# A change to a kernel

A Trainium2 kernel in Tile. Each change is traced through the code before it is run; then its result is given, and at the end why.

## The inputs

From the reference program:

~~~python
D_MODEL = 1024
BATCH = 1
SEQ = 512
DEPTH = 1
GRID_W = 64
CTX_LEN = 256
N_HEADS = 8
HEAD_DIM = 128
D_GDN = N_HEADS * HEAD_DIM
CONV_K = 5
GDN_CHUNK = 64
SGU_GROUPS = 8
SGU_GROUP_DIM = 128
D_SGU = SGU_GROUPS * SGU_GROUP_DIM
SGU_CHUNK = 128
ROWS_PER_CHUNK = SGU_CHUNK // GRID_W
N_EXPERT_GROUPS = 4
EXPERTS_PER_GROUP = 8
N_EXPERTS = N_EXPERT_GROUPS * EXPERTS_PER_GROUP
TOP_K = 2
D_EXPERT = 256
N_MOD = 6
EPS = 1e-6
COL_BETA = 3 * D_GDN
COL_A = COL_BETA + 2 * N_HEADS
COL_Z = COL_A + 2 * N_HEADS
COL_U = COL_Z + D_GDN
COL_V = COL_U + D_SGU
COL_GATE = COL_V + D_SGU
D_IN = COL_GATE + 2 * D_MODEL
kernel_name = 'hybrid_gdn_sgu_hmoe_dit_block'
~~~

The reference program's inputs, by name, type and shape:

~~~text
x: float32 [1, 512, 1024]
c: float32 [1, 1024]
ctx: float32 [1, 256, 1024]
c_ctx: float32 [1024]
ada_w: float32 [1, 1024, 6144]
ada_b: float32 [1, 6144]
norm_mix_g: float32 [1, 1024]
w_in: float32 [1, 1024, 8224]
conv_w: float32 [1, 5, 3072]
a_log: float32 [1, 2, 8]
dt_bias: float32 [1, 2, 8]
gdn_norm_g: float32 [1, 128]
sgu_ln_g: float32 [1, 1024]
sgu_ln_b: float32 [1, 1024]
sgu_w: float32 [1, 8, 128, 128]
sgu_b: float32 [1, 8, 128]
w_branch_a: float32 [1, 1024, 1024]
w_branch_b: float32 [1, 1024, 1024]
w_out: float32 [1, 1024, 1024]
norm_ffn_g: float32 [1, 1024]
router_group_w: float32 [1, 1024, 4]
router_group_b: float32 [1, 4]
router_expert_w: float32 [1, 1024, 32]
router_expert_b: float32 [1, 32]
expert_w1: float32 [1, 32, 1024, 256]
expert_w3: float32 [1, 32, 1024, 256]
expert_w2: float32 [1, 32, 256, 1024]
final_norm_g: float32 [1024]
~~~

## The kernel

This version passes the check below. Parts that the changes do not touch are left out, as marked.

~~~python
from contextlib import ExitStack
import numpy as np
import concourse.bass as bass
import concourse.tile as tile
from concourse import bass_utils, mybir
from concourse import bacc as _bacc
from concourse._compat import with_exitstack
F32 = mybir.dt.float32
F32R = mybir.dt.float32r
I32 = mybir.dt.int32
U32 = mybir.dt.uint32
AF = mybir.ActivationFunctionType
ALU = mybir.AluOpType
PSUM = bass.MemoryType.PSUM
DRAM = bass.MemoryType.DRAM
MUL, ADD, SUB = ALU.mult, ALU.add, ALU.subtract
D = 1024
KT = 8
T = 512
TC = 256
H = 8
NP = 4
NCC, NLC = 2, 4
# ... lines 24 to 30 stand in the diff
YROWS = BASE + 64 * NL
EPS = 1e-6
TZ, TU, TV, TG = 24, 32, 40, 48
def bc(ap, axis, n):
    shape = list(ap.shape)
    idx = [slice(None)] * len(shape)
    idx.insert(axis, None)
    shape.insert(axis, n)
    return ap[tuple(idx)].to_broadcast(shape)
class K:
    def __init__(self, ctx, tc, I, O):
        self.ctx, self.tc, self.nc, self.I, self.O = ctx, tc, tc.nc, I, O
        self.q = 0
        self.chain, self.cpos, self.pace_of = [], 0, 4
    def pool(self, name, bufs=1, space=None, es=None):
        kw = {} if space is None else {"space": space}
        return (es or self.ctx).enter_context(self.tc.tile_pool(name=name, bufs=bufs, **kw))
    def mm3(self, ps, wh, wl, xh, xl, kts=KT, first=True, last=True):
        mm = lambda *a, **k: self.pace(self.nc.tensor.matmul(*a, **k))
        for kt in range(kts):
            mm(ps, wh(kt), xh(kt), start=first and kt == 0, stop=False)
            mm(ps, wh(kt), xl(kt), start=False, stop=False)
            mm(ps, wl(kt), xh(kt), start=False, stop=last and kt == kts - 1)
    ER, ER2, EY, HB = 8, 8, 3, 2
    PIECES, XL = ((0, 32), (32, 48), (48, 64), (64, 96), (96, 128)), (3,)
    PACE, LAG, LEAD = (4, 4, 4, 4), 2, (180, 120, 60, 60)
    def after(self, op, first):
        self.tc.add_manual_dep(op.ins, first.ins.name, mybir.DependencyInfo(mybir.DependencyClass.NoSync, mybir.DependencyReason.DATA),
                               reason="order")
    def pace(self, mm):
        g = int(self.cpos // self.pace_of) - self.LAG
        self.cpos += 1
        if 0 <= g < len(self.chain):
            self.tc.add_manual_dep(mm.ins, self.chain[g].name,
                                   mybir.DependencyInfo(mybir.DependencyClass.NoSync, mybir.DependencyReason.DATA),
                                   reason="scan first")
        return mm
# ... lines 68 to 91 left out
    def split(self, hi, lo, src, lo_eng=None):
        nc = self.nc
        a = nc.scalar.copy(hi, src)
        b = (lo_eng or nc.vector).tensor_tensor(lo, src, hi.bitcast(F32), op=SUB)
# ... lines 96 to 103 left out
    def ada_end(self, r, ps, pool):
        nc = self.nc
        sb = pool.tile([128, 512], F32, tag="stage", bufs=2, name="ada_sb")
        self.ada_op = nc.scalar.copy(sb, ps)
# ... lines 108 to 150 left out
        es = ExitStack()
# ... lines 152 to 187 left out
    def wtile(self, src, n=128):
# ... lines 189 to 191 left out
        nc.sync.dma_start(raw, src)
        self.q += 1
        ops = self.split(wh, wl, raw, nc.gpsimd if self.q % 3 == 0 else nc.vector)
        if self.q <= 2:
            for op, first in zip(ops, self.first[self.q - 1]):
                self.after(op, first)
# ... lines 198 to 204 left out
    def gates(self):
        nc, c = self.nc, self.c
        es = ExitStack()
# ... lines 208 to 214 left out
        nc.scalar.copy(raw[:, :TC], pc[0:48])
        nc.scalar.copy(raw[:, TC:], px[0:48])
# ... lines 217 to 222 left out
        nc.vector.tensor_tensor(by_n(a), cols(0), bc(self.dtb, 1, NCH), op=ADD)
# ... lines 224 to 250 left out
        nc.vector.tensor_tensor(g, sp, bc(na, 2, NCH), op=MUL)
# ... lines 252 to 275 left out
        for i, t in enumerate((Gf, flat(eG))):
# ... lines 277 to 280 left out
            nc.scalar.copy(rs, pr)
            nc.sync.dma_start(self.rowsd[i].rearrange("k m t -> m k t"), rs)
        es.close()
    def rows(self, i, k, q, m0):
        return bc(self.rowsd[i, k, NM * q + m0:NM * q + NM].rearrange("m t -> (m t)"), 0, 128)
# ... lines 286 to 296 left out
    def pair_front(self, q):
# ... lines 298 to 305 left out
        for d in range(2):
            nc.gpsimd.tensor_tensor(gr[:, d], gr[:, d], bc(self.G[:, d, q], 2, 128), op=SUB)
        E = gr[:, 1]
        nc.vector.tensor_tensor(E, gr[:, 0], gr[:, 1], op=ALU.min)
        nc.scalar.activation(E, E, AF.Exp)
        for kind, base in (("k", 8), ("v", 16), ("q", 0)):
            t = by_head({"k": kT, "q": qT, "v": vt}[kind])
            for h in range(2):
                ct = base + 2 * q + h
                w = self.wtile(self.I["win"][ct])
# ... lines 316 to 326 left out
            if kind == "k":
                X, n1, cf = self.k_side(P, q, kT, gr, E)
            if kind == "v":
                for g in range(0, NM, 4):
# ... lines 331 to 333 left out
                    nc.vector.tensor_tensor(vt[:, g:g + 4], pt, bc(n1[:, g:g + 4], 2, 128), op=MUL)
        Tm = self.inverse(q, gr[:, 0], X)
# ... lines 336 to 358 left out
        nc.gpsimd.tensor_tensor(S[:, 1], S[:, 0], bc(self.mdn, 1, NML), op=MUL)
        nc.gpsimd.tensor_tensor(S[:, 0], S[:, 0], bc(self.mup, 1, NML), op=MUL)
        return dict(q=q, kT=kT, qd=qd, ktok=ktok, vtok=vt, T=Tm, S=S, cq=cq, cf=cf, st=[None, None])
    def k_side(self, P, q, kT, gr, E):
# ... lines 363 to 376 left out
        nc.vector.tensor_tensor(cf[:, 0], bq, bc(ss, 1, 2), op=MUL)
        nc.gpsimd.tensor_tensor(cf[:, 1], self.bdec[:, :, q], bc(ss, 1, 2), op=MUL)
# ... lines 379 to 391 left out
    def subst(self, L):
# ... lines 393 to 395 left out
        X = self.xp.tile([112, 32, 32], F32, tag="X", name="X")
        XT = self.xp.tile([112, 32, 32], F32, tag="XT", name="XT")
        nc.gpsimd.memset(X[32:64], 0.0)
        for d in range(2):
            for sub in range(2):
                for b in range(2):
                    p0 = 24 * sub + 12 * b
                    r0 = 64 * b + 32 * sub
                    dst = X[64 + p0:64 + p0 + 12] if d else XT[p0:p0 + 12]
                    nc.sync.dma_start(dst, ld[r0:r0 + 32, :, r0:r0 + 32].rearrange("r n c -> n r c"))
        nc.scalar.copy(X[0:48], XT[0:48].rearrange("p r c -> p c r"))
        nc.gpsimd.affine_select(out=X, in_=X, compare_op=ALU.is_gt, fill=0.0, base=0,
                                pattern=[[1, 32], [-1, 32]], channel_multiplier=0)
        for j in range(1, 31):
# ... lines 410 to 412 left out
            nc.vector.tensor_tensor(tv, bc(X[:, j + 1:, j], 2, j), bc(X[:, j, :j], 1, m), op=MUL)
            nc.vector.tensor_tensor(X[:, j + 1:, :j], X[:, j + 1:, :j], tv, op=ADD)
        nc.gpsimd.memset(X.rearrange("p r c -> p (r c)")[:, 0:1024:33], 1.0)
        XT = self.xp.tile([112, 32, 32], F32, tag="XT", name="XT2")
        nc.scalar.copy(XT, X.rearrange("p r c -> p c r"))
        td = self.dp.tile([2, 112, 32, 32], F32, tag="Td", bufs=2, name="Td")
        nc.sync.dma_start(td[0], X)
        nc.sync.dma_start(td[1], XT)
        return td
    def inverse(self, q, L, td):
        nc = self.nc
        U = self.Tm[q % 2]
# ... lines 425 to 433 left out
        for b in range(2):
            for d in range(2):
                for sub in range(2):
                    nc.sync.dma_start(U[band(sub, b), d, :, band(sub, b)], blk(1 - d, d, sub, b))
# ... lines 438 to 449 left out
        nc.scalar.copy(Q, pq)
        pu = self.ps.tile([128, NM, 32], F32, tag="ms", bufs=2, name="pun")
        for n in range(NM):
            for b in range(2):
                for d in range(2):
                    i, o = band(1 - d, b), band(d, b)
                    nc.tensor.matmul(pu[o, n, :], Q[i, n, :], U[i, d, n, i], start=True, stop=True,
                                     tile_position=(i.start, o.start))
        put = self.ps.tile([128, NM, 32], F32, tag="ms", bufs=2, name="put")
        for n in range(NM):
            for d in range(2):
                i = band(1 - d, d)
                nc.tensor.matmul(put[i, n, :], U[i, d, n, i], Q[i, n, :], start=True, stop=True,
                                 tile_position=(i.start, i.start))
        for b in range(2):
            for d in range(2):
                o = band(d, b)
                nc.vector.tensor_copy(U[o, d, :, band(1 - d, b)], pu[o])
        for d in range(2):
            i = band(1 - d, d)
            nc.scalar.copy(AT[i, :, c32(d)], put[i])
        Q = self.xp.tile([128, NM, 64], F32, tag="X", name="Q64")
        for n0, nn in ((0, 8), (8, 4)):
# ... lines 473 to 478 left out
            nc.scalar.copy(Q[:, n0:n0 + nn], pq[:, :nn])
        for n0, nn in ((0, 8), (8, 4)):
            pu = self.ps.tile([128, 8, 64], F32, tag="ms", bufs=2, name="puh")
            for j in range(nn):
                for d in range(2):
                    i, o = half(1 - d), half(d)
                    nc.tensor.matmul(pu[o, j, :], Q[i, n0 + j, :], U[i, d, n0 + j, i], start=True, stop=True,
                                     tile_position=(i.start, o.start))
            for d in range(2):
                o = half(d)
                nc.vector.tensor_copy(U[o, d, n0:n0 + nn, half(1 - d)], pu[o, :nn])
        return U
    def scan_step(self, c, step, d):
# ... lines 492 to 496 left out
        lat, last = n >= NCC, step == NCH - 1
# ... lines 498 to 504 left out
        else:
            if not last:
                dec = P.tile([128, 2, 128], F32, tag=f"dec{d}", name="dec")
                nc.gpsimd.tensor_tensor(dec, st, bc(self.gl[:, d, q, ms[0]:ms[1] + 1], 2, 128), op=MUL)
            for h, m in enumerate(ms):
                i = nc.tensor.matmul(pk[:, h], c["kT"][:, m, :], st[:, h, :], start=True, stop=True)
            hops.append(i.ins)
            R = P.tile([128, 2, 128], F32, tag=f"R{d}", name="R")
            for h, m in enumerate(ms):
                nc.vector.scalar_tensor_tensor(R[:, h], pk[:, h], self.neG[:, d, q, m:m + 1], c["vtok"][:, m, :], op0=MUL, op1=ADD)
        for h, m in enumerate(ms):
            i = nc.tensor.matmul(pv[:, h], c["T"][:, d, m, :], R[:, h], start=True, stop=True)
        hops.append(i.ins)
        ns = None
        if not last:
            vd = P.tile([128, 2, 128], F32, tag=f"vd{d}", name="vd")
            for h, m in enumerate(ms):
                nc.scalar.activation(vd[:, h], pv[:, h], AF.Copy, scale=c["cf"][:, 1, d, m:m + 1])
            for h, m in enumerate(ms):
                i = nc.tensor.matmul(pk[:, h], c["ktok"][:, m, :], vd[:, h], start=True, stop=True)
            hops.append(i.ins)
# ... lines 526 to 530 left out
        if lat:
            j = n - NCC
            vn = P.tile([128, 2, 128], F32, tag=f"vn{d}", name="vn")
            for h, m in enumerate(ms):
                nc.scalar.activation(vn[:, h], pv[:, h], AF.Copy, scale=c["cf"][:, 0, d, m:m + 1])
            if d == 0:
                c["po"], c["end"] = self.psc.tile([128, 2, 2, 128], F32, tag="po", name="po"), None
            po = c["po"][:, d]
            for h in range(2):
                m = 2 * j + h
                i = nc.tensor.matmul(po[:, h], c["qd"][:, d, m, :], st[:, h, :], start=True, stop=False)
                if c["end"]:
                    self.after(i, c["end"])
                c["end"] = nc.tensor.matmul(po[:, h], c["S"][:, d, m, :], vn[:, h], start=False, stop=True)
            o = c["o"][:, 2 * j:2 * j + 2, :]
            if step - NCC < NLC // 2:
                nc.scalar.copy(o, po)
# ... lines 548 to 558 left out
    def pair_out(self, c):
# ... lines 560 to 573 left out
        nc.gpsimd.tensor_tensor(o, o, bc(r, 2, 128), op=MUL)
# ... lines 575 to 585 left out
    def fill(self, n=1):
        for _ in range(n):
            if self.fills:
                self.fills.pop(0)()
    def col_tile(self, tile_i, dst, func, scale=1.0):
        nc = self.nc
        w = self.wtile(self.I["win"][tile_i])
# ... lines 593 to 596 left out
        if dst is not None:
            d = nc.sync.dma_start(dst, t)
            for _ in range(2):
                if self.zero:
                    self.after(self.zero.pop(0)(), d)
# ... lines 602 to 608 left out
    def sgu(self, bp, mp):
# ... lines 610 to 616 left out
        nc.scalar.dma_start(t2, bc(I["bs"], 0, 128))
# ... lines 618 to 623 left out
        for j in range(8):
# ... lines 625 to 629 left out
            nc.scalar.copy(v[:, j], pt)
# ... lines 631 to 646 left out
        for g in range(8):
# ... lines 648 to 653 left out
            nc.vector.scalar_tensor_tensor(t.rearrange("p (n q) -> p n q", n=4), pm, lng[:, g:g + 1],
                                           bc(t2[:, g, :], 1, 4), op0=MUL, op1=ADD)
# ... lines 656 to 658 left out
    def load_split(self, srcs, pool):
# ... lines 660 to 662 left out
        for k, src in enumerate(srcs):
            y = pool.tile([128, T], F32, tag="yl", bufs=2, name="yl")
            nc.scalar.dma_start(y, src)
# ... lines 666 to 676 left out
    def col_row(self, name, col, pool, rpool=None):
# ... lines 678 to 681 left out
        nc.scalar.copy(sb, pt)
        d = self.dp.tile([8, 128], F32, name=name + "d")
        nc.sync.dma_start(d, sb)
        row = (rpool or pool).tile([128, D], F32, name=name)
        nc.sync.dma_start(row, bc(d.rearrange("k p -> (k p)"), 0, 128))
        return row
# ... lines 688 to 697 left out
    def tail_rows(self, pool):
# ... lines 699 to 709 left out
        nc.scalar.dma_start(br, bc(I["br"], 0, 128))
        w3 = pool.tile([128, KT, 36], F32, name="w3")
        nc.gpsimd.tensor_tensor(w3, wr, bc(self.mods[1][:, 0, 8:16], 2, 36), op=MUL)
        nc.gpsimd.tensor_tensor(wr, wr, bc(sc, 2, 36), op=MUL)
# ... lines 714 to 718 left out
    def tail_mix(self, RM, R3):
        nc, I, c = self.nc, self.I, self.c
        es = ExitStack()
# ... lines 722 to 725 left out
        self.m5 = self.col_row("m5r", self.mods[2][:, 0, 8:16], op, self.ep)
        lg = self.ep.tile([128, 4, 36], F32, name="lg")
# ... lines 728 to 734 left out
        self.load_parts(self.ER)
        for n in range(4):
            x1 = xs[n] if n < 3 else load(n)
            for h in range(2):
                po = (psq if n % 2 else self.ps).tile([128, 512], F32, tag="wx", bufs=2, name="pwo")
                ts = slice(128 * n, 128 * n + 128)
                cs = slice(512 * h, 512 * h + 512)
                self.mm3(po, lambda kt: mhi[:, kt, ts], lambda kt: mlo[:, kt, ts],
                         lambda kt: wo[kt][0][:, cs], lambda kt: wo[kt][1][:, cs])
                nc.vector.tensor_tensor(po, po, m2[:, cs], op=MUL)
                nc.vector.tensor_tensor(x1[:, cs], x1[:, cs], po, op=ADD)
            nc.scalar.dma_start(self.x1d[128 * n:128 * n + 128], x1)
            xT = op.tile([128, KT, 128], F32, tag="xT", bufs=1, name="xT")
            for g in range(2):
                pt = self.ps.tile([128, 4, 128], F32, tag="ms", bufs=2, name="pht")
                for j in range(4):
                    k = 4 * g + j
                    nc.tensor.transpose(pt[:, j, :], x1[:, 128 * k:128 * k + 128], self.ident)
                if g:
                    nc.vector.tensor_copy(xT[:, 4 * g:4 * g + 4, :], pt)
                else:
                    nc.scalar.copy(xT[:, 4 * g:4 * g + 4, :], pt)
            pl = self.ps.tile([128, 36], F32, tag="ms", bufs=2, name="plg")
            for kt in range(KT):
                nc.tensor.matmul(pl, xT[:, kt, :], wr[:, kt, :], start=kt == 0, stop=kt == KT - 1)
            ss = op.tile([128, 2], F32, tag="ss2", bufs=2, name="ss2")
            sq = psq.tile([128, D], F32, tag="sq", bufs=1, name="sqx")
            nc.scalar.activation(sq, x1, AF.Square, accum_out=ss[:, 0:1])
            self.norm = nc.scalar.activation(ss[:, 1:2], ss[:, 0:1], AF.Sqrt, scale=1.0 / D, bias=self.eps[:, 0:1])
            nc.vector.reciprocal(ss[:, 1:2], ss[:, 1:2])
            nc.vector.scalar_tensor_tensor(lg[:, n, :], pl, ss[:, 1:2], br, op0=MUL, op1=ADD)
            nc.gpsimd.tensor_tensor(x1, x1, m4, op=MUL)
            nc.vector.scalar_tensor_tensor(x1, x1, ss[:, 1:2], m3, op0=MUL, op1=ADD)
            nc.sync.dma_start(h2d[128 * n:128 * n + 128], x1)
        self.h2d = h2d
        es.close()
        RM.close()
        self.xs = self.pool("xs")
        self.eh = self.pool("eh")
        self.er2 = self.pool("er2")
# ... lines 775 to 781 stand in the diff
        self.iot = lambda t, pat, base=0: nc.gpsimd.iota(t, pattern=pat, base=base, channel_multiplier=0,
                                                         allow_small_or_imprecise_dtypes=True)
        self.w8 = ep.tile([128, 8], F32, name="w8")
        self.iot(self.w8, [[-1, 8]], 8)
        self.we = ep.tile([128, 32], F32, name="we")
# ... lines 787 to 794 stand in the diff
        self.iot(self.row, [[1, 128]])
    def first_max(self, p, w, tag, out=None):
        nc, rp = self.nc, self.ep
        n = p.shape[-1]
        mx = rp.tile([128, 4], F32, name=tag + "m")
        nc.vector.tensor_reduce(mx, p, axis=mybir.AxisListType.X, op=ALU.max)
        eq = rp.tile([128, 4, n], F32, name=tag + "e")
        nc.vector.tensor_tensor(eq, p, bc(mx, 2, n), op=ALU.is_equal)
        nc.vector.tensor_tensor(eq, eq, bc(w, 1, 4), op=MUL)
        if out is None:
            out = rp.tile([128, 4], F32, name=tag + "i")
        nc.vector.tensor_reduce(out, eq, axis=mybir.AxisListType.X, op=ALU.max)
        return mx, out, eq
    def route(self, lg):
        nc, c = self.nc, self.c
        es = ExitStack()
        with self.tc.using_default_side("right"):
            rp = self.rp = self.pool("rp", es=es)
        self.psm = self.pool("psm2", space=PSUM)
        X = mybir.AxisListType.X
        BF = mybir.dt.bfloat16
        iot, w8, we, thr, row = self.iot, self.w8, self.we, self.thr, self.row
        ap = self.ep
        gl, le = lg[:, :, 0:4], lg[:, :, 4:36].rearrange("p n (g e) -> p n g e", g=4)
        gm, gi, geq = self.first_max(gl, w8[:, 4:8], "g")
        nc.vector.tensor_tensor(geq, geq, bc(gi, 2, 4), op=ALU.is_equal)
        t4 = ap.tile([128, 4, 4, 8], F32, name="t4")
        nc.vector.tensor_tensor(t4, le, bc(geq, 3, 8), op=MUL)
        li = ap.tile([128, 4, 8], F32, name="li")
        nc.vector.tensor_reduce(li, t4.rearrange("p n g e -> p n e g"), axis=X, op=ADD)
        ei = ap.tile([128, 2, 4], F32, name="ei")
        l1, i1, eq = self.first_max(li, w8, "a", ei[:, 0])
        nc.vector.tensor_tensor(eq, eq, bc(i1, 2, 8), op=ALU.is_equal)
        nc.vector.scalar_tensor_tensor(li, eq, -3.0e38, li, op0=MUL, op1=ADD)
        l2, _, _ = self.first_max(li, w8, "b", ei[:, 1])
        nc.vector.scalar_tensor_tensor(ei, bc(gi, 1, 2), 8.0, ei, op0=MUL, op1=ADD)
        e8 = ei.rearrange("p k n -> p (k n)")
        OH = ap.tile([128, 8, 32], BF, name="OH")
        nc.vector.tensor_tensor(OH, bc(we, 1, 8), bc(e8, 2, 32), op=ALU.is_equal)
        LT = ap.tile([128, 8, 32], BF, name="LT")
        nc.vector.tensor_tensor(LT, bc(e8, 2, 32), bc(we, 1, 8), op=ALU.is_gt)
        pr = self.ps.tile([128, 4, 32], F32, tag="ms", bufs=2, name="prk")
        for n in range(4):
            ops = [(self.onesb if j < n else self.lt, OH[:, 4 * k + j]) for k in range(2) for j in range(n + 1)]
            ops += [(self.onesb, LT[:, i]) for i in range(8)]
            for i, (a, b) in enumerate(ops):
                nc.tensor.matmul(pr[:, n, :], a, b, start=i == 0, stop=i == len(ops) - 1)
        slot = rp.tile([128, 2, 4, 32], F32, name="slot")
        nc.vector.tensor_tensor(slot, OH.rearrange("p (k n) e -> p k n e", k=2), bc(pr, 1, 2), op=MUL)
        pos = rp.tile([128, 2, 4], F32, name="pos")
        nc.vector.tensor_reduce(pos, slot, axis=X, op=ADD)
        pc = self.ps.tile([128, 2, 32], F32, tag="ms", bufs=2, name="pct")
        for k, t in ((0, LT), (1, OH)):
            for i in range(8):
                nc.tensor.matmul(pc[:, k], self.onesb, t[:, i], start=i == 0, stop=i == 7)
        nc.scalar.copy(self.off, pc[:, 0])
        nc.scalar.copy(self.count, pc[:, 1])
        p8 = pos.rearrange("p k n -> p (k n)")
        ge = rp.tile([128, 8, 9], F32, name="ge")
        nc.vector.tensor_tensor(ge, bc(p8, 2, 9), bc(thr, 1, 8), op=ALU.is_ge)
        r8 = rp.tile([128, 8], F32, name="r8")
        nc.vector.tensor_reduce(r8, ge[:, :, 1:8], axis=X, op=ADD)
        nc.vector.scalar_tensor_tensor(r8, r8, -128.0, p8, op0=MUL, op1=ADD)
        ohr = rp.tile([128, 8, 128], BF, name="ohr")
        for i in range(0, 8, 4):
            nc.vector.tensor_tensor(ohr[:, i:i + 4], bc(row, 1, 4), bc(r8[:, i:i + 4], 2, 128), op=ALU.is_equal)
        ohj = rp.tile([128, 8, 8], F32, name="ohj")
        nc.gpsimd.tensor_tensor(ohj, ge[:, :, 0:8], ge[:, :, 1:9], op=SUB)
        jt = rp.tile([128, 2, 8, 8], BF, name="jt")
        for o in range(2):
            nc.gpsimd.tensor_tensor(jt[:, o], ohj, bc(self.tokn[:, o], 2, 8), op=MUL)
        ptk = self.ps.tile([128, 2, 8], F32, tag="ms", bufs=2, name="ptk")
        for i in range(8):
            nc.tensor.matmul(ptk, ohr[:, i, :], jt[:, :, i, :], start=i == 0, stop=i == 7)
        tkf = rp.tile([128, 8], F32, name="tkf")
        nc.vector.tensor_reduce(tkf, ptk.rearrange("p o j -> p j o"), axis=X, op=ADD)
        tki = self.tki
        self.last = nc.vector.tensor_copy(tki, tkf)
        win = rp.tile([128, 32], F32, name="win")
        self.after(nc.vector.tensor_scalar(win, self.off, 2.0 * T - 64, None, op0=ALU.min), self.last)
        nc.vector.tensor_copy(self.offi, win[0:1])
        eg = rp.tile([128, 4, 4], F32, name="eg")
        self.after(nc.vector.tensor_tensor(eg, gl, bc(gm, 2, 4), op=SUB), self.last)
        nc.scalar.activation(eg, eg, AF.Exp)
        pg = rp.tile([128, 4], F32, name="pg_")
        nc.vector.tensor_reduce(pg, eg, axis=X, op=ADD)
        e2 = rp.tile([128, 4], F32, name="e2")
        self.after(nc.vector.tensor_tensor(e2, l2, l1, op=SUB), self.last)
        nc.scalar.activation(e2, e2, AF.Exp)
# ... lines 884 to 889 stand in the diff
            xg = two[:, j % 2]
            gather = nc.gpsimd.indirect_dma_start(out=xg, out_offset=None, in_=self.h2d,
                                                  in_offset=bass.IndirectOffsetOnAxis(ap=tki[:, j:j + 1], axis=0))
            pt = self.psm.tile([128, 8, 128], F32, tag="p2", bufs=2, name="pxt")
            for k in range(KT):
# ... lines 895 to 917 stand in the diff
        nc.vector.tensor_scalar(ce[:, NS:], rank, float(NB), None, op0=ALU.min)
        nc.vector.tensor_tensor(ce[:, NS:], ce[:, NS:], rank, op=ADD)
        nc.vector.tensor_scalar(de[:, NS:], ce[:, NS:], 64.0, float(CAP * NS), op0=MUL, op1=ADD)
        nc.vector.tensor_scalar(ce, de, float(CAP), None, op0=ADD)
        self.after(nc.gpsimd.tensor_tensor(de, de, win, op=SUB), gather)
        dl = rp.tile([128, 2, 8], F32, name="dl")
        for i, t in enumerate((de, ce)):
            nc.gpsimd.tensor_tensor(slot.rearrange("p k n e -> p (k n) e"), OH, bc(t, 1, 8), op=MUL)
            d = nc.vector.tensor_reduce(dl[:, i], slot.rearrange("p k n e -> p (k n) e"), axis=X, op=ADD)
            self.after(d, self.last)
        yrow = rp.tile([128, 8], F32, name="yrow")
        nc.vector.tensor_tensor(yrow, p8, dl[:, 0], op=ADD)
        past = rp.tile([128, 8], F32, name="past")
        nc.vector.tensor_tensor(past, yrow, dl[:, 1], op=ALU.is_ge)
        nc.vector.tensor_scalar(dl[:, 0], dl[:, 0], -1.0, float(YROWS), op0=MUL, op1=ADD)
        nc.vector.tensor_tensor(past, past, dl[:, 0], op=MUL)
        nc.vector.tensor_tensor(yrow, yrow, past, op=ADD)
        nc.vector.tensor_copy(self.posi, yrow)
        es.close()
    def moe_setup(self):
        nc, c = self.nc, self.c
        BF = mybir.dt.bfloat16
        self.onesb = c.tile([128, 128], BF, name="onesb")
        nc.gpsimd.memset(self.onesb, 1.0)
        self.lt = c.tile([128, 128], BF, name="lt")
        nc.gpsimd.affine_select(out=self.lt, in_=self.onesb, compare_op=ALU.is_gt, fill=0.0, base=0,
                                pattern=[[1, 128]], channel_multiplier=-1)
        self.tokn = c.tile([128, 2, 8], F32, name="tokn")
        for o, (pat, m) in enumerate((([[0, 8]], 1), ([[0, 2], [128, 4]], 0))):
            nc.gpsimd.iota(self.tokn[:, o], pattern=pat, base=0, channel_multiplier=m, allow_small_or_imprecise_dtypes=True)
        self.gate = c.tile([128, 2, 4], F32, name="gate")
        self.count = c.tile([128, 32], F32, name="count")
# ... lines 950 to 956 stand in the diff
    def define_rows(self):
        nc = self.nc
        v = self.ysort[:BASE].rearrange("(e s r) d -> s r e d", s=4, r=32)
        u = self.ysort[BASE:YROWS].rearrange("(e s r) d -> s r e d", s=2, r=32)
# ... lines 961 to 968 stand in the diff
            i, self.nraw = self.nraw, self.nraw + 1
            second = self.er2 and (i < self.ER + self.ER2 or i % (self.ER + self.ER2) >= self.ER) and i >= self.ER
        if second:
# ... lines 972 to 985 stand in the diff
        self.LOADS += outs(len(self.U) - 1)
    def load_parts(self, n):
        nc = self.nc
        while self.loaded < min(n, 96):
            e, k = self.LOADS[self.loaded]
            r = self.eraw_tile("eraw")
            if e < NS:
# ... lines 993 to 1018 stand in the diff
                r = slice(n * i, n * i + n)
                kw = {} if n == 128 else dict(tile_position=(0, n * i))
                nc.tensor.matmul(p13[r], xw[:, kt, r], w[i][kt // 4][:, kt % 4, :], start=kt == 0, stop=kt == KT - 1, **kw)
        hid = ew.tile([128, 256], F32, tag="hid", bufs=1, name="hid")
        nc.scalar.activation(hid, p13[:, 0:256], AF.Silu)
        nc.vector.tensor_tensor(hid, hid, p13[:, 256:512], op=MUL)
        pt = self.ps.tile([128, 2, 128], F32, tag="ms", bufs=2, name="pht2")
        for j in range(2):
# ... lines 1027 to 1040 stand in the diff
                for i in range(len(es)):
                    r = slice(n * i, n * i + n)
                    kw = {} if n == 128 else dict(tile_position=(0, n * i))
                    nc.tensor.matmul(p2[r, h, :], hT[:, kt, r], w2[i][:, kt, 512 * h:512 * h + 512],
                                     start=kt == 0, stop=kt == 1, **kw)
# ... lines 1046 to 1059 stand in the diff
        nc.vector.tensor_reduce(mx, self.count[0:1, :], axis=mybir.AxisListType.X, op=ALU.max)
        v = nc.values_load(mx, min_val=0, max_val=T, skip_runtime_bounds_check_because="an expert has at most T tokens")
        with tc.If(v > 128):
            pidx = ew.tile([128, 1], F32, name="pidx")
            nc.gpsimd.iota(pidx, pattern=[[0, 1]], base=0, channel_multiplier=1, allow_small_or_imprecise_dtypes=True)
            dst = ew.tile([128, 3, 32], I32, name="dst")
            tkd = self.dp.tile([2 * T + 3 * 128 + 128, 1], I32, name="tkd")
            zt = ew.tile([128, 4], I32, name="zt")
            nc.vector.memset(zt, 0)
            nc.sync.dma_start(tkd[2 * T:].rearrange("(j p) o -> p (j o)", p=128), zt)
            nc.sync.dma_start(tkd[:2 * T].rearrange("(j p) o -> p (j o)", p=128), self.tki)
            for w in range(3):
                a = ew.tile([128, 32], F32, tag="ova", name="ova")
                nc.vector.tensor_scalar(a, self.count, pidx, -128.0 * (w + 1), op0=SUB, op1=ADD)
                nc.vector.tensor_scalar(a, a, 0.0, 1048576.0, op0=ALU.is_le, op1=MUL)
                nc.vector.tensor_tensor(a, a, self.off, op=ADD)
                nc.vector.tensor_scalar(a, a, pidx, 128.0 * (w + 1) + YROWS, op0=ADD, op1=ADD)
                nc.vector.tensor_copy(dst[:, w, :], a)
            cnt = ew.tile([1, 32], I32, name="cnt")
            nc.vector.tensor_copy(cnt, self.count[0:1, :])
            with tc.For_i(0, 32, 1) as e:
                v = nc.values_load(cnt[0:1, bass.ds(e, 1)], min_val=0, max_val=T,
                                   skip_runtime_bounds_check_because="an expert has at most T tokens")
                for w in range(3):
                    with tc.If(v > 128 * (w + 1)):
                        self.expert_dyn(e, w, dst, tkd)
    def expert_dyn(self, e, w, dst, tkd):
        nc, ew = self.nc, self.ew
        ET = mybir.EngineType
        o = nc.values_load(self.offi[0:1, bass.ds(e, 1)], engines=(ET.SP,), min_val=0, max_val=2 * T,
                           skip_runtime_bounds_check_because="a count of the 2 T assignments")
        di = ew.tile([128, 1], I32, tag="di", name="di")
        nc.vector.tensor_copy(di, dst[:, w, bass.ds(e, 1)])
        si = ew.tile([128, 1], I32, tag="dsi", name="dsi")
        nc.sync.dma_start(si, tkd[bass.ds(o + 128 * (w + 1), 128), :])
        raw = []
        for k in range(3):
            r = self.eraw_tile("draw")
            nc.sync.dma_start(r, self.I["we"][bass.ds(e, 1), k].rearrange("o p f -> (o p) f"))
            raw.append(r)
        xg = ew.tile([128, D], F32, tag="ey", bufs=self.EY, name="dxg")
        nc.gpsimd.indirect_dma_start(out=xg, out_offset=None, in_=self.h2d,
                                     in_offset=bass.IndirectOffsetOnAxis(ap=si, axis=0))
        buf = self.eraw_tile("dbuf").rearrange("p (k t) -> p k t", t=128)
        xT, hT = buf[:, 0:KT], buf[:, KT:KT + 2]
# ... lines 1105 to 1115 left out
        for k in range(2):
            pt = self.ps.tile([128, 128], F32, tag="ms", bufs=2, name="dpt2")
            nc.tensor.transpose(pt, hid[:, 128 * k:128 * k + 128], self.ident)
            nc.vector.tensor_copy(hT[:, k, :], pt)
        y = ew.tile([128, D], F32, tag="ey", bufs=self.EY, name="dy")
        for h in range(2):
            p2 = self.ps.tile([128, 512], F32, tag="wx", bufs=2, name="dp2")
            for k in range(2):
                nc.tensor.matmul(p2, hT[:, k, :], raw[2][:, 1024 * k + 512 * h:1024 * k + 512 * h + 512],
                                 start=k == 0, stop=k == 1)
            nc.vector.tensor_tensor(y[:, 512 * h:512 * h + 512], p2, self.m5[:, 512 * h:512 * h + 512], op=MUL)
        nc.gpsimd.indirect_dma_start(out=self.ysort, out_offset=bass.IndirectOffsetOnAxis(ap=di, axis=0),
                                     in_=y, in_offset=None, bounds_check=YROWS + 2 * T - 1, oob_is_err=False)
    def combine_load(self):
        nc, I = self.nc, self.I
        row = self.xst.rearrange("p k t -> p (k t)")
        self.xs4 = [row[:, D * n:D * n + D] for n in range(4)]
        self.gr = row[:, 4 * D:5 * D]
        self.res_load([n for n in range(5) if n not in self.XL])
    def res_load(self, ns, first=None):
        for n in ns:
            i = self.nc.sync.dma_start(*((self.xs4[n], self.x1d[128 * n:128 * n + 128]) if n < 4 else (self.gr, bc(self.I["fg"], 0, 128))))
            if first:
                self.after(i, first)
    def combine(self):
        nc, ew = self.nc, self.ew
        gr, xs = self.gr, self.xs4
        for n in range(4):
            y = self.eraw_tile("yk").rearrange("p (k d) -> p k d", k=2)
            for k in range(2):
                g = nc.gpsimd.indirect_dma_start(out=y[:, k, :], out_offset=None, in_=self.ysort,
                                                 in_offset=bass.IndirectOffsetOnAxis(ap=self.posi[:, 4 * k + n:4 * k + n + 1], axis=0))
# ... lines 1148 to 1164 left out
    def run(self):
# ... lines 1166 to 1169 left out
        L0, L1, L2, L3, L5, R1, R3 = (ExitStack() for _ in range(7))
# ... lines 1171 to 1210 left out
        self.fill(100)
        es = ExitStack()
        with right():
            bp = self.pool("bp", es=es)
            mp = self.pool("mp", es=es)
        hi, lo = self.sgu(bp, mp)
        md = self.dp.tile([8, 128, T], F32, name="md")
        for j in range(8):
            t = self.branch(j, 8 + j, self.I["wb"][j], hi, lo, bp)
            nc.scalar.dma_start(md[j], t)
        es.close()
        L2.close()
        L0.close()
        RM = ExitStack()
        with right():
            rr = self.pool("rr", es=R3)
            rm = self.pool("rm", es=RM)
        self.mhi = rm.tile([128, 8, T], F32R, name="mhi")
        self.mlo = rm.tile([128, 8, T], F32R, name="mlo")
        self.tail_rows(rr)
        yp = self.pool("yp", es=L3)
        yhi, ylo = self.load_split([self.yd[k // 2][:, k % 2] for k in range(8)], yp)
        for j in range(8):
            t = self.branch(j, j, self.I["wa"][j], yhi, ylo, yp)
            b = yp.tile([128, T], F32, tag="mb", bufs=2, name="mb")
            nc.scalar.dma_start(b, md[j])
            nc.vector.tensor_tensor(t, t, b, op=ADD)
            self.split(self.mhi[:, j, :], self.mlo[:, j, :], t)
        self.load_wo(rm)
        L3.close()
        L1.close()
        self.ep = self.pool("ep")
        self.x1d = self.dp.tile([T, D], F32, name="x1d")
        self.er = self.pool("er")
        self.eraw, self.parts, self.hids, self.loaded = {}, {}, {}, 0
        self.nraw, self.er2, self.eid = 0, None, {}
# ... lines 1247 to 1261 stand in the diff
def pack(x, c, ctx, c_ctx, ada_w, ada_b, norm_mix_g, w_in, conv_w, a_log, dt_bias, gdn_norm_g,
         sgu_ln_g, sgu_ln_b, sgu_w, sgu_b, w_branch_a, w_branch_b, w_out, norm_ffn_g,
         router_group_w, router_group_b, router_expert_w, router_expert_b,
         expert_w1, expert_w3, expert_w2, final_norm_g):
    A = lambda t: np.ascontiguousarray(np.asarray(t))
    cm = lambda t: A(np.asarray(t).T.reshape(KT, 128, -1).transpose(1, 0, 2))
    col = lambda v: A(np.asarray(v).reshape(-1, 128).T)
    tiles = lambda w: A(np.asarray(w).reshape(KT, 128, -1, 128).transpose(2, 1, 0, 3))
    w = np.asarray(w_in)[0]
    I = {}
    I["xt"] = cm(np.asarray(x)[0])
    I["ct"] = cm(np.asarray(ctx)[0])
    cc = np.zeros((128, KT, 32), np.float32)
    cc[:, :, 0] = col(np.asarray(c)[0])
    cc[:, :, 1] = col(c_ctx)
    I["cc"] = cc
    I["adaw"] = A(np.asarray(ada_w)[0].reshape(KT, 128, 3, 2, 2, 512).transpose(2, 0, 3, 1, 4, 5))
    I["adab"] = col(np.asarray(ada_b)[0])
    I["gmix"] = col(np.asarray(norm_mix_g)[0])
    I["gffn"] = col(np.asarray(norm_ffn_g)[0])
    I["win"] = np.concatenate([tiles(w[:, :3072]), tiles(w[:, 3104:])], 0)
    wba = np.zeros((D, 48), np.float32)
    wba[:, 0:16] = w[:, 3072 + 16:3072 + 32]
    wba[:, 16:32] = w[:, 3072:3072 + 16]
    dup = np.broadcast_to(np.stack([np.asarray(a_log)[0], np.asarray(dt_bias)[0]]).reshape(2, 1, 8, 2), (2, 128, 8, 2))
    I["wba"] = A(wba.reshape(KT, 128, 48).transpose(1, 0, 2))
    I["alog"], I["dtb"] = A(dup[0]), A(dup[1])
    I["convw"] = A(np.asarray(conv_w)[0].reshape(5, 24, 128).transpose(2, 1, 0))
    I["gng"] = col(np.asarray(gdn_norm_g)[0])
    I["wst"] = A(np.asarray(sgu_w)[0].transpose(2, 0, 1))
    I["bs"] = A(np.asarray(sgu_b)[0])
    I["lng"] = col(np.asarray(sgu_ln_g)[0])
    I["lnb"] = col(np.asarray(sgu_ln_b)[0])
    I["wa"] = tiles(np.asarray(w_branch_a)[0])
    I["wb"] = tiles(np.asarray(w_branch_b)[0])
    I["wo"] = A(np.asarray(w_out)[0])
# ... lines 1298 to 1304 left out
    w2 = np.asarray(expert_w2)[0].reshape(32, 2, 128, D).transpose(0, 2, 1, 3).reshape(32, 1, 128, 2048)
    I["we"] = np.concatenate([w13, w2], 1)
# ... lines 1307 to 1319 left out
~~~

## The check

Each version is built for the chip and then run in the instruction-level simulator with its race detector on. The run must end, and the outputs must be finite and agree with the reference within bounds. A version can fail by a data race, a semaphore race, a deadlock, NaN or inf, wrong values, a read of memory that it has not written, or a refusal by the build. The simulator fills memory that was never written with NaN and refuses most reads of bytes that still belong to an earlier tile. Tile gives a tile its slot at its first write; tiles of one tag take their slots in the order in which the code first writes them, while other ready work may be reordered; a deadlock over slots is found when the kernel is built.

## Change 1, to the kernel above

~~~diff
--- before.py
+++ after.py
@@ -24,7 +24,7 @@
 NCH = NCC + NLC
 NM, NML = 2 * NCH, 2 * NLC
 CAP = 128
-NS, NB = 5, 15
+NS, NB, NW = 3, 15, 5
 NR = 32 - NS
 NL = NR - NB
 BASE = CAP * (NS + NB)
@@ -775,7 +775,7 @@
         self.xst = self.xs.tile([128, KT, 2 * T + 64], F32, name="xst")
         R3.close()
         nc.gpsimd.memset(self.xst[:, :, 2 * T:], 0.0)
-        self.load_parts(self.ER + self.ER2 - 4)
+        self.load_parts(3 * NS)
         self.route(lg)
     def route_tiles(self):
         nc, ep = self.nc, self.ep
@@ -787,8 +787,8 @@
         self.iot(self.we, [[-1, 32]], 40)
         self.thr = ep.tile([128, 9], F32, name="thr")
         self.iot(self.thr, [[128, 9]])
-        self.thr27 = ep.tile([128, NR], F32, name="thr27")
-        self.iot(self.thr27, [[1, NR]])
+        self.thrr = ep.tile([128, NR], F32, name="thrr")
+        self.iot(self.thrr, [[1, NR]])
         self.ids = ep.tile([128, NR], F32, name="ids")
         self.iot(self.ids, [[1, NR]], NS)
         self.row = ep.tile([128, 128], F32, name="row")
@@ -884,6 +884,20 @@
         nc.vector.scalar_tensor_tensor(pg, e2, 1.0, pg, op0=ADD, op1=MUL)
         nc.vector.reciprocal(self.gate[:, 0, :], pg)
         nc.vector.tensor_tensor(self.gate[:, 1, :], self.gate[:, 0, :], e2, op=MUL)
+        kk = rp.tile([128, NR], F32, name="kk")
+        self.after(nc.vector.scalar_tensor_tensor(kk, self.count[:, NS:], 32.0, we[:, NS:], op0=MUL, op1=ADD), self.last)
+        rel = rp.tile([128, NR, NR], BF, name="rel")
+        nc.vector.tensor_tensor(rel, bc(kk, 1, NR), bc(kk, 2, NR), op=ALU.is_gt)
+        rank = rp.tile([128, NR], F32, name="rank")
+        nc.vector.tensor_reduce(rank, rel, axis=X, op=ADD)
+        nc.vector.tensor_tensor(rel[0:1], bc(self.thrr[0:1], 2, NR), bc(rank[0:1], 1, NR), op=ALU.is_equal)
+        trr = rp.tile([1, NR, NR], F32, name="trr")
+        def by_rank(i, t):
+            nc.vector.tensor_tensor(trr, rel[0:1], bc(t, 1, NR), op=MUL)
+            by = rp.tile([1, NR], F32, tag="by", name="by")
+            nc.vector.tensor_reduce(by, trr, axis=X, op=ADD)
+            nc.vector.tensor_copy(self.byi[i], by)
+        by_rank(0, self.ids[0:1])
         for j in range(8):
             if j % 2 == 0:
                 two = self.eraw_tile("xg", True).rearrange("p (k d) -> p k d", k=2)
@@ -895,23 +909,12 @@
                 nc.tensor.transpose(pt[:, k, :], xg[:, 128 * k:128 * k + 128], self.ident)
             nc.scalar.copy(self.xst[:, 0:4, 128 * j:128 * j + 128], pt[:, 0:4])
             nc.vector.tensor_copy(self.xst[:, 4:8, 128 * j:128 * j + 128], pt[:, 4:8])
-        kk = rp.tile([128, NR], F32, name="kk")
-        self.after(nc.vector.scalar_tensor_tensor(kk, self.count[:, NS:], 32.0, we[:, NS:], op0=MUL, op1=ADD), self.last)
-        rel = rp.tile([128, NR, NR], BF, name="rel")
-        nc.vector.tensor_tensor(rel, bc(kk, 1, NR), bc(kk, 2, NR), op=ALU.is_gt)
-        rank = rp.tile([128, NR], F32, name="rank")
-        nc.vector.tensor_reduce(rank, rel, axis=X, op=ADD)
         end = rp.tile([1, 32], F32, name="end")
         nc.gpsimd.tensor_tensor(end, self.off[0:1], win[0:1], op=SUB)
         nc.gpsimd.tensor_tensor(end, end, self.count[0:1], op=ADD)
         nc.gpsimd.tensor_copy(self.cnti, end)
-        nc.vector.tensor_tensor(rel[0:1], bc(self.thr27[0:1], 2, NR), bc(rank[0:1], 1, NR), op=ALU.is_equal)
-        t27 = rp.tile([1, NR, NR], F32, name="t27")
-        by = rp.tile([1, 3, NR], F32, name="by")
-        for i, t in enumerate((self.ids[0:1], win[0:1, NS:], end[:, NS:])):
-            nc.vector.tensor_tensor(t27, rel[0:1], bc(t, 1, NR), op=MUL)
-            nc.vector.tensor_reduce(by[:, i], t27, axis=X, op=ADD)
-        nc.vector.tensor_copy(self.byi, by)
+        by_rank(1, win[0:1, NS:])
+        by_rank(2, end[:, NS:])
         de = rp.tile([128, 32], F32, name="de")
         iot(de, [[CAP, 32]])
         ce = rp.tile([128, 32], F32, name="ce")
@@ -950,7 +953,7 @@
         self.off = c.tile([128, 32], F32, name="off")
         self.offi = c.tile([1, 32], I32, name="offi")
         self.cnti = c.tile([1, 32], I32, name="cnti")
-        self.byi = c.tile([1, 3, NR], I32, name="byi")
+        self.byi = [c.tile([1, NR], I32, name=f"byi{i}") for i in range(3)]
         self.posi = c.tile([128, 8], I32, name="posi")
         self.tki = c.tile([128, 8], I32, name="tki")
         self.ysort = self.dp.tile([YROWS + 2 * T, D], F32, name="ysort")
@@ -961,8 +964,8 @@
         w = self.ysort[YROWS:].rearrange("(e r) d -> e r d", r=128)
         src = self.I["wo"][0:128]
         src4 = src.rearrange("(r e) d -> r e d", e=4)
-        return [lambda b=b, e=e: nc.sync.dma_start(v[b, :, e:e + 4], src4) for b in range(1, 4) for e in range(0, NS + NB, 4)] + \
-            [lambda e=e: nc.sync.dma_start(u[1, :, e:e + 4], src4) for e in range(0, NL, 4)] + \
+        return [lambda b=b, e=e: nc.sync.dma_start(v[b, :, e:min(e + 4, NS + NB)], src4[:, :min(4, NS + NB - e)]) for b in range(1, 4) for e in range(0, NS + NB, 4)] + \
+            [lambda e=e: nc.sync.dma_start(u[1, :, e:min(e + 4, NL)], src4[:, :min(4, NL - e)]) for e in range(0, NL, 4)] + \
             [lambda e=e: nc.sync.dma_start(w[e], src) for e in range(2 * T // 128)]
     def eraw_tile(self, name, second=None):
         if second is None:
@@ -972,14 +975,14 @@
             return self.er2.tile([128, 2048], F32, tag="eraw2", bufs=self.ER2, name=name)
         return self.er.tile([128, 2048], F32, tag="eraw", bufs=self.ER, name=name)
     def units(self):
-        big = [((NS + r,), True) for r in range(NB)]
-        small = [((NS + r, NS + r + 1), True) for r in range(NB, NR, 2)]
-        self.U = [((e,), False) for e in range(NS)]
+        big = [(NS + r,) for r in range(NW)]
+        small = [(NS + r, NS + r + 1) for r in range(NW, NR, 2)]
+        self.U = [(e,) for e in range(NS)]
         while big or small:
-            self.U += big[:3] + small[:1]
-            big, small = big[3:], small[1:]
-        ins = lambda u: [(e, k) for e in self.U[u][0] for k in range(2)]
-        outs = lambda u: [(e, 2) for e in self.U[u][0]]
+            self.U += big[:1] + small[:2]
+            big, small = big[1:], small[2:]
+        ins = lambda u: [(e, k) for e in self.U[u] for k in range(2)]
+        outs = lambda u: [(e, 2) for e in self.U[u]]
         self.LOADS = ins(0)
         for u in range(1, len(self.U)):
             self.LOADS += ins(u) + outs(u - 1)
@@ -993,26 +996,24 @@
                 nc.sync.dma_start(r, self.I["we"][e, k])
             else:
                 if e not in self.eid:
-                    self.eid[e] = nc.values_load(self.byi[0:1, 0, e - NS:e - NS + 1], engines=(mybir.EngineType.SP,),
+                    self.eid[e] = nc.values_load(self.byi[0][0:1, e - NS:e - NS + 1], engines=(mybir.EngineType.SP,),
                                                  min_val=NS, max_val=31, skip_runtime_bounds_check_because="an expert")
                 nc.sync.dma_start(r, self.I["we"][bass.ds(self.eid[e], 1), k].rearrange("o p f -> (o p) f"))
             self.eraw[e, k] = r
             self.loaded += 1
-    def unit_in(self, u):
+    def window(self, es, past=0):
+        nc = self.nc
+        n = 128 // len(es)
+        xw = self.eh.tile([128, KT, 128], F32, tag="exw", bufs=2, name="exw")
+        for i, e in enumerate(es):
+            src = self.offi[0:1, e:e + 1] if e < NS else self.byi[1][0:1, e - NS:e - NS + 1]
+            o = nc.values_load(src, engines=(mybir.EngineType.Activation,), min_val=0, max_val=2 * T - 64,
+                               skip_runtime_bounds_check_because="the windows lie inside the tile")
+            nc.scalar.copy(xw[:, :, n * i:n * i + n], self.xst[:, :, bass.ds(o + past, n)])
+        return xw
+    def unit_in(self, es, w, xw):
         nc, ew = self.nc, self.ew
-        ET = mybir.EngineType
-        es, _ = self.U[u]
         n = 128 // len(es)
-        w = [[self.eraw.pop((e, k)).rearrange("p (k c) -> p k c", k=4) for k in range(2)] for e in es]
-        if u == 0:
-            xw = self.xst[:, :, 0:128]
-        else:
-            xw = self.eh.tile([128, KT, 128], F32, tag="exw", bufs=2, name="exw")
-            for i, e in enumerate(es):
-                src = self.offi[0:1, e:e + 1] if e < NS else self.byi[0:1, 1, e - NS:e - NS + 1]
-                o = nc.values_load(src, engines=(ET.Activation,), min_val=0, max_val=2 * T - 64,
-                                   skip_runtime_bounds_check_because="the windows lie inside the tile")
-                nc.scalar.copy(xw[:, :, n * i:n * i + n], self.xst[:, :, bass.ds(o, n)])
         p13 = self.ps.tile([128, 512], F32, tag="wx", bufs=2, name="p13")
         for kt in range(KT):
             for i in range(len(es)):
@@ -1027,14 +1028,14 @@
             nc.tensor.transpose(pt[:, j, :], hid[:, 128 * j:128 * j + 128], self.ident)
         hT = ew.tile([128, 2, 128], F32, tag="hT", bufs=self.HB, name="hT")
         nc.vector.tensor_copy(hT, pt)
-        self.hids[u] = hT
-    def unit_out(self, u):
+        return hT
+    def rows_of(self, e):
+        return self.nc.values_load(self.cnti[0:1, e:e + 1] if e < NS else self.byi[2][0:1, e - NS:e - NS + 1],
+                                   engines=(mybir.EngineType.SP,), min_val=0, max_val=2 * T,
+                                   skip_runtime_bounds_check_because="an expert has at most T tokens")
+    def unit_out(self, es, w2, hT, past=0):
         nc, ew = self.nc, self.ew
-        ET = mybir.EngineType
-        es, _ = self.U[u]
         n = 128 // len(es)
-        hT = self.hids.pop(u)
-        w2 = [self.eraw.pop((e, 2)).rearrange("p (k c) -> p k c", k=2) for e in es]
         p2 = self.psm.tile([128, 2, 512], F32, tag="p2", bufs=2, name="p2")
         for h in range(2):
             for kt in range(2):
@@ -1046,14 +1047,34 @@
         y = ew.tile([128, D], F32, tag="ey", bufs=self.EY, name="ey")
         nc.vector.tensor_tensor(y, p2.rearrange("p a b -> p (a b)"), self.m5, op=MUL)
         for i, e in enumerate(es):
-            src = self.cnti[0:1, e:e + 1] if e < NS else self.byi[0:1, 2, e - NS:e - NS + 1]
-            m = nc.values_load(src, engines=(ET.SP,), min_val=0, max_val=2 * T,
-                               skip_runtime_bounds_check_because="an expert has at most T tokens")
-            row = CAP * e if n == 128 else BASE + 64 * (e - NS - NB)
+            m = self.rows_of(e)
+            row = CAP * e if e < NS + NB else BASE + 64 * (e - NS - NB)
             for a, b in self.PIECES:
-                if a < n:
+                if past <= a < past + n:
                     kw = dict(cond=m > a) if a else {}
-                    nc.sync.dma_start(self.ysort[row + a:row + b], y[n * i + a:n * i + b], **kw)
+                    nc.sync.dma_start(self.ysort[row + a:row + b], y[n * i + a - past:n * i + b - past], **kw)
+    def second(self, es, w, w2):
+        src = self.byi[2][0:1, es[0] - NS:es[0] - NS + 1]
+        m = self.nc.values_load(src, min_val=0, max_val=2 * T, skip_runtime_bounds_check_because="an expert has at most T tokens")
+        with self.tc.If(m > 64):
+            self.unit_out(es, w2, self.unit_in(es, w, self.window(es, 64)), 64)
+    def experts(self):
+        done, cur = 0, None
+        for u in range(len(self.U) + 1):
+            self.load_parts(done + self.ER + self.ER2)
+            last, cur = cur, None
+            if u < len(self.U):
+                es = self.U[u]
+                w = [[self.eraw.pop((e, k)).rearrange("p (k c) -> p k c", k=4) for k in range(2)] for e in es]
+                cur = es, w, self.unit_in(es, w, self.window(es) if u else self.xst[:, :, 0:128])
+                done += 2 if len(es) == 1 else 0
+            if last:
+                es, w, hT = last
+                w2 = [self.eraw.pop((e, 2)).rearrange("p (k c) -> p k c", k=2) for e in es]
+                self.unit_out(es, w2, hT)
+                done += 1 if len(es) == 1 else 6
+                if len(es) == 2 and es[0] < NS + NB:
+                    self.second(es, w, w2)
     def overflow(self):
         nc, tc, ew = self.nc, self.tc, self.ew
         mx = ew.tile([1, 1], I32, name="mx")
@@ -1247,15 +1268,7 @@
         self.units()
         self.tail_mix(RM, R3)
         self.ew = self.pool("ew")
-        done = 0
-        for u in range(len(self.U) + 1):
-            self.load_parts(done + self.ER + self.ER2 + 3)
-            if u < len(self.U):
-                self.unit_in(u)
-                done += 2 * len(self.U[u][0])
-            if u:
-                self.unit_out(u - 1)
-                done += len(self.U[u - 1][0])
+        self.experts()
         self.combine_load()
         self.overflow()
         self.combine()
~~~

### Trace

1. The hunks, in order.
 - Constants: NS 5→3, NB stays 15, new NW=5. So NR=29, NL=14, BASE=128·18=2304, YROWS=2304+896=3200.
 - `tail_mix`: `load_parts(self.ER + self.ER2 - 4)` (12) becomes `load_parts(3 * NS)` (9).
 - `thr27` becomes `thrr`.
 - `route`: the rank work moves before the gathers, `by_rank` writes `self.byi[i]`, and new tiles are `trr` and tag `by`.
 - `byi` becomes three [1,29] tiles.
 - `define_rows`: clipped last slices of `v` and `u`.
 - `units`: 3 singles, 5 wide singles, 12 pairs; `load_parts` reads `self.byi[0]`.
 - `unit_in`/`unit_out` are split into `window`, `unit_in`, `rows_of`, `unit_out`, `second`, `experts`; they touch tags `exw`, `wx`, `p2`, `ms`, `ey` and `hT`.
 - `run`: the loop becomes `self.experts()`.

2. Constants against row layout. For rank<15, `de` = 64·2·rank+384 = 128·(3+rank), which equals `CAP * e` with e=3+rank. For rank 15 it is 64·30+384=2304=BASE, which matches `BASE + 64 * (e - NS - NB)` at e=18. The total of assignments is 1024, so rank 15 has at most 1024/16=64 rows and fits its 64. The numbers agree.

3. `units()` by hand. U = (0),(1),(2),(3),(8,9),(10,11),(4),(12,13),(14,15),…, 20 units in all. `self.LOADS = ins(0)` gives (0,0),(0,1). Trip u=1 adds (1,0),(1,1),(0,2), making 5. Trip u=2 adds (2,0),(2,1),(1,2), making 8. Trip u=3 adds ins(3) first: (3,0),(3,1), then (2,2). So indices 0 to 7 name experts below 3, and index 8 is (3,0). Only 3·NS−1=8 loads precede the first ranked one, because `outs(2)` comes after `ins(3)`.

4. Does the new bound in `tail_mix` stay below index 8? An earlier line there, `self.load_parts(self.ER)`, takes `loaded` to 8. Then `self.load_parts(3 * NS)` runs `while self.loaded < min(n, 96)` with n=9, so one more trip occurs, with e=3, k=0. The test `if e < NS` is 3<3, false. The else branch finds 3 not in `self.eid` and issues `nc.values_load(self.byi[0][0:1, e - NS:e - NS + 1], engines=(SP,), ...)`, reading `byi[0][0,0]`.

5. Who has written `byi[0]` by then? `moe_setup` only creates it: `self.byi = [c.tile([1, NR], I32, ...)]`. Its printed writer is `nc.vector.tensor_copy(self.byi[i], by)` inside `by_rank`, first called as `by_rank(0, self.ids[0:1])` in `route`. `self.route(lg)` is the line after `load_parts(3 * NS)`. Dependencies follow the order in which the code issues accesses, so the later copy can only be a write after this read; it cannot feed it. In the old code NS=5 gave 2+3·4=14 leading loads and the bound was 12, so no ranked load came early. Here the read is of bytes with no producer. `self.eid[3]` then also keeps that register for loads (3,1) and (3,2).

6. Could an unseen part fill `byi[0]` earlier? The name is new in this diff, and every changed line is printed; its only printed write is in `by_rank`. An omitted unchanged line cannot name a list element `byi[0]` usefully, since `byi` was a single tile before. The suspicion stands.

7. `route` otherwise. `kk` follows `self.last`, which is assigned above it. `rel[0:1]` is overwritten after `rank` was reduced from it. `trr` is [1,29,29] and `bc(t,1,29)` matches for `ids[0:1]`, `win[0:1, 3:]` and `end[:, 3:]`. Both inputs start in partition 0, so the Trainium skill's rule about VectorE inputs in different quadrants is not touched. `by` is copied out before its next tile. Growth is a few hundred bytes per partition.

8. `define_rows`. The `v` starts are 0,4,8,12,16; the last slice is 16:18 with `src4[:, :2]`, both [32,2,D]. The `u` starts are 0,4,8,12; the last is 12:14, also two wide. The list has 15+4+8=27 entries, and `if self.zero` is tested before each pop. Closed.

9. `window` and `second`. The limit is o≤960; with past=64 and n=64 the end is 1088, the size 2T+64 of `xst`. If off>960, end ≤64, so `m > 64` implies off≤960 and end=count. Ranks descend, so testing es[0] covers es[1]. In `unit_out` with past=64 the pieces are (64,96),(96,128); for i=1 the y rows are 64..128. In bounds.

10. Slots of `eraw`/`eraw2`. At u=4 the limit is 27, and at u=5 it is 28. Loads 24 to 27 need four `eraw2` slots; loads 8, 9 and 10 and load 15, (3,2), have been consumed by then, while 11 to 14 hold the weights of (8,9). Four are free, exactly enough. At u=6 the limit 34 asks for two `eraw` slots, 32 and 33; loads 20 and 21, the outputs of (8,9), are consumed. At u=7 the limit is 42: loads 16 to 23 are all consumed, which serves 32 to 39, and 24 and 25 serve 40 and 41. No cycle shows in these trips; later trips were not counted one by one.

11. Weighing. The layout, the second half windows and the slots traced all close. The ninth load does not: it reads `byi[0]` before `route` writes it, on every schedule and for every input. That is a read of never-written memory on SP, met before any expert runs. Had the value been taken anyway, the index into `we` would be meaningless and probably out of bounds, which is the same class. A build-time objection to reading a tile without a slot is the lesser alternative. The forecast is failure by that read.

Verdict before the run: it reads memory that it has not written, or goes out of bounds (chance of passing: 4 in 100).

### Result

The version read memory that it had not written, or went out of bounds.

~~~text
RuntimeError: Attempt to read data for sbuf tensor byi0_103 (id: 22) accessed memory that's uninitialized
~~~

## Trying a fix

Step 4 found this fault. The tensor `byi0_103` in the message is `self.byi[0]`, which load index 8, (3, 0), reads before `route` writes it. The bound must be 8, the count of leading fixed loads, so `3 * NS - 1` is the correct term.

~~~diff
--- before.py
+++ after.py
@@ -776,5 +776,5 @@
         R3.close()
         nc.gpsimd.memset(self.xst[:, :, 2 * T:], 0.0)
-        self.load_parts(3 * NS)
+        self.load_parts(3 * NS - 1)
         self.route(lg)
     def route_tiles(self):
~~~

Eight loads, indices 0 to 7, name experts 0 to 2; load 8 now follows `by_rank(0, ...)` in `route`, so its register read has a producer. It moves behind the four `xg` tiles in `eraw2`, whose eight slots leave four free meanwhile. The first run reached simulation, so the build accepted the later slots, although trip 9 looks tight. The new `second` blocks and half windows remain unexecuted and are the main risk. Chance of passing: 79 in 100.

The patched version passed the check.

The pass confirms that no ranked load comes ahead of `route`; whether `m > 64` held is not shown, and the patched version was not run on a chip. The patch cures the fault. "The bound must be 8" is too strong: any bound up to 8 serves, since `self.load_parts(self.ER)` has issued eight loads and the patched call issues none. It gives up the ninth early load; reordering `self.LOADS` in `units` could keep it.

## Why change 1 failed

A read is ordered only after writes that the code issues before it, so a later copy cannot feed it. That rule comes from the code's order and the run. Before the change, 2+4·3=14 static loads stood against a bound of 12. By the code, a chip would be harmed too: SP would take leftover bytes as an expert number, with the runtime bounds check skipped.

The trace in hindsight. Steps 3 to 5 decided it, and they hold. The message settles the alternative in step 11, since the failure came as a read in a run and not as a build objection.

The 20 units, the limits 27, 28, 34 and 42 in step 10, and the 27 fills in step 8 stand on a recount. Step 10 leaves out the four `xg` tiles in the `eraw2` slots and loads 28 to 31, and says itself that later trips were not counted. One of those is tight: at u=9 the limit is 49, and load 47 needs the slot of load 31, whose last use is in `second` of the same trip. The patched version passed with that limit unchanged. Step 6 argues from the new name about omitted lines; the message bears it out. No second fault showed.

To carry over. When a prefetch bound or the load order in a Tile kernel changes, list the load order and check that no item below the bound needs an index tile that the code writes only after the prefetch call.
